# A change to a kernel

A Trainium2 kernel in raw Bass. Each change is traced through the code before it is run; then its result is given, and at the end why.

## The inputs

From the reference program:

~~~python
D_MODEL = 2048
BATCH = 1
SEQ = 256
DEPTH = 1
HEAD_DIM = 128
N_MIX_HEADS = D_MODEL // HEAD_DIM
NSA_HEADS = N_MIX_HEADS // 2
NSA_KV_GROUPS = 2
NSA_HPG = NSA_HEADS // NSA_KV_GROUPS
NSA_CMP_STRIDE = 16
NSA_CMP_LEN = 2 * NSA_CMP_STRIDE
NSA_SEL_BLOCK = 64
NSA_TOPN = 16
NSA_WINDOW = 512
NSA_FORCE_BONUS = 1.0e4
MOBA_HEADS = N_MIX_HEADS - NSA_HEADS
MOBA_BLOCK = 256
MOBA_TOPK = 3
Q_BLK = 64
MEM_LEN = 256
XA_HEADS = 4
XA_DIM = 128
PEER_HEADS = 8
PEER_NKEYS = 128
PEER_NEXPERTS = PEER_NKEYS * PEER_NKEYS
PEER_QDIM = 256
PEER_TOPK = 16
PEER_TOK_BLK = 128
DN_ALPHA = (2 * DEPTH) ** 0.25
DN_BETA = (8 * DEPTH) ** -0.25
LN_EPS = 1e-5
NSA_Q_COLS = NSA_HEADS * HEAD_DIM
NSA_KV_COLS = NSA_KV_GROUPS * HEAD_DIM
NSA_GATE_COLS = NSA_HEADS * 3
MOBA_COLS = MOBA_HEADS * HEAD_DIM
IN_SPLITS = [NSA_Q_COLS] + [NSA_KV_COLS] * 6 + [NSA_GATE_COLS] + [MOBA_COLS] * 3
IN_COLS = sum(IN_SPLITS)
kernel_name = 'nsa_moba_peer_deepnorm_hybrid'
def setup_inputs(seed: int = 0) -> dict:
    key = jax.random.key(seed)
    ks = jax.random.split(key, 24)
    nrm = lambda k, shape, s: jax.random.normal(k, shape, jnp.float32) * s
    L = DEPTH
    return {
        'x': nrm(ks[0], (BATCH, SEQ, D_MODEL), 1.0),
        'mem': nrm(ks[1], (BATCH, MEM_LEN, D_MODEL), 1.0),
        'w_in': nrm(ks[2], (L, D_MODEL, IN_COLS), D_MODEL ** -0.5),
        'cmp_pe_k': nrm(ks[3], (L, NSA_CMP_LEN, HEAD_DIM), 0.1),
        'cmp_w1_k': nrm(ks[4], (L, NSA_CMP_LEN, HEAD_DIM, HEAD_DIM), (NSA_CMP_LEN * HEAD_DIM) ** -0.5),
        'cmp_w2_k': nrm(ks[5], (L, HEAD_DIM, HEAD_DIM), HEAD_DIM ** -0.5),
        'cmp_pe_v': nrm(ks[6], (L, NSA_CMP_LEN, HEAD_DIM), 0.1),
        'cmp_w1_v': nrm(ks[7], (L, NSA_CMP_LEN, HEAD_DIM, HEAD_DIM), (NSA_CMP_LEN * HEAD_DIM) ** -0.5),
        'cmp_w2_v': nrm(ks[8], (L, HEAD_DIM, HEAD_DIM), HEAD_DIM ** -0.5),
        'w_out': nrm(ks[9], (L, NSA_Q_COLS + MOBA_COLS, D_MODEL), DN_BETA * (NSA_Q_COLS + MOBA_COLS) ** -0.5),
        'ln1_g': 1.0 + nrm(ks[10], (L, D_MODEL), 0.01),
        'ln1_b': nrm(ks[11], (L, D_MODEL), 0.01),
        'xa_wq': nrm(ks[12], (L, D_MODEL, XA_HEADS * XA_DIM), D_MODEL ** -0.5),
        'xa_wkv': nrm(ks[13], (L, D_MODEL, 2 * XA_HEADS * XA_DIM), D_MODEL ** -0.5),
        'xa_wo': nrm(ks[14], (L, XA_HEADS * XA_DIM, D_MODEL), DN_BETA * (XA_HEADS * XA_DIM) ** -0.5),
        'ln2_g': 1.0 + nrm(ks[15], (L, D_MODEL), 0.01),
        'ln2_b': nrm(ks[16], (L, D_MODEL), 0.01),
        'peer_wq': nrm(ks[17], (L, D_MODEL, PEER_HEADS * PEER_QDIM), D_MODEL ** -0.5),
        'peer_subkeys': nrm(ks[18], (L, PEER_HEADS, 2, PEER_NKEYS, PEER_QDIM // 2), (PEER_QDIM // 2) ** -0.5),
        'peer_u': nrm(ks[19], (L, PEER_NEXPERTS, D_MODEL), D_MODEL ** -0.5),
        'peer_v': nrm(ks[20], (L, PEER_NEXPERTS, D_MODEL), DN_BETA),
        'ln3_g': 1.0 + nrm(ks[21], (L, D_MODEL), 0.01),
        'ln3_b': nrm(ks[22], (L, D_MODEL), 0.01),
    }
def setup_inputs(seed=0):
    import zlib
    import numpy as np
    out = dict(_drawn_inputs(seed))
    spreads = {}
    factors = {'cmp_pe_k': 7.832, 'ln3_g': 5.529, 'ln3_b': 5.651}
    for name, (base, spread) in spreads.items():
        noise = np.random.default_rng([zlib.crc32(name.encode()), seed]).standard_normal(out[name].shape)
        drawn = base * np.exp(spread * noise) if base else spread * noise
        out[name] = __import__('jax').numpy.asarray(drawn.astype(out[name].dtype))
    for name, factor in factors.items():
        out[name] = (out[name] * factor).astype(out[name].dtype)
    return out
~~~

## The kernel

This version passes the check below. Parts that the changes do not touch are left out, as marked.

~~~python
from contextlib import ExitStack
import concourse.bass as bass
from concourse import mybir
F32 = mybir.dt.float32
F32R = mybir.dt.float32r
U32 = mybir.dt.uint32
ALU = mybir.AluOpType
ACT = mybir.ActivationFunctionType
AX_X = mybir.AxisListType.X
P = 128
T = 256
TT = T // P
D = 2048
KO = D // P
NQ = D // 512
HD = 128
NSA_H, MOBA_H, GROUPS = 8, 8, 2
CMP_STRIDE, CMP_LEN = 16, 32
N_CMP = T // CMP_STRIDE - 1
XA_H = 4
PEER_H, NKEYS, TOPK = 8, 128, 16
SCALE = float(HD) ** -0.5
ALPHA = 2.0 ** 0.25
EPS = 1e-5
MASKED = -1.0e30
TAKEN = -3.0e38
SLOPES = [2.0 ** (-(i + 1) / 2.0) for i in range(16)]
S_KC = 0
S_W1K = 8
S_NQ = 10
S_W1V = 18
S_GATE = 20
S_V = 21
S_MQK = 33
S_WOUT = 49
S_XK = 65
S_XV = 69
S_XQ = 73
S_XO = 77
S_PQ = 81
EARLY_G = 5
S_U0 = 97
S_V0 = S_U0 + 8 * EARLY_G
S_PEER = S_V0 + 8 * EARLY_G
GROUPS_P = 16
LATE_G = GROUPS_P - EARLY_G
PER_G = 16
N_SLOTS = S_PEER + LATE_G * PER_G
N_EARLY = 8 * EARLY_G
R = 4
AHEAD = R - 1
RP = 8
RV = 4
RH = 3
RL = 5
U_SPLIT = 8
PER_S = U_SPLIT + 8
ND = 192
NS = T - ND
PAIRS = PEER_H * TOPK
GATHERS = PAIRS * NS // P
BUFS = 3
N_NQ, N_GATE, N_MQK, N_XK, N_XQ, N_PQ, N_U = 8, 16, 17, 33, 37, 41, 57
B_KS, B_KW, B_NQ, B_MQ = 0, 2, 4, 12
A_X = 4
A_MIX = A_X + 4
A_MEM = A_MIX + 4
A_H1 = A_MEM + 8
A_XO = A_H1 + XA_H
A_H2 = A_XO + 8
PLAIN = (S_W1K, S_W1K + 1, S_W1V, S_W1V + 1)
UNITS = 24
DEEP = 3
QUAD = 4
STAGE_T = 16
SQ = STAGE_T // QUAD
N_STAGE = ND // STAGE_T
QUADS = ND // QUAD
WHILE_LOADING = 4
CHOICE_S = 8 * EARLY_G - QUADS // 4 - WHILE_LOADING
GELU_G = 8
GELU_I = 6
H2_AT = 31
V_FIRST = 5
IN_G, IN_LOADING, IN_V0, IN_LATE = 12, 2, 16, 10
IN_LATE_U = 6
class Steps:
    def __init__(self, eng, sem):
        self.eng, self.sem, self.n = eng, sem, 0
    def done(self, ins):
        ins.then_inc(self.sem, 1)
        self.n += 1
    def settle(self):
        self.eng.wait_ge(self.sem, self.n)
def build(nc, a):
    with ExitStack() as ctx:
        def sb(name, shape, dt=F32, c=ctx):
            return c.enter_context(nc.sbuf_tensor(name, shape, dt))
        def sem(name):
            return ctx.enter_context(nc.semaphore(name))
        bank = [ctx.enter_context(nc.psum_tensor(f"bank{i}", [P, 512], F32)) for i in range(8)]
# ... lines 102 to 123 left out
        with ExitStack() as c0:
            CW = T + 16
# ... lines 126 to 179 left out
        apair = sb("apair", [P, GATHERS])
        wpair = sb("wpair", [P, GATHERS])
# ... lines 182 to 194 left out
            subk = sb("subk", [P, 16, P], c=c3)
            sc = sb("sc", [P, 16, P], c=c3)
        with ExitStack() as c3:
            oh1 = sb("oh1", [P, 2, QUAD, P], c=c3)
            oh2 = sb("oh2", [P, 2, QUAD, P], c=c3)
        with ExitStack() as c3:
            w_split = sb("w_split", [P, 8, 2 * ND], F32R, c3)
            wt = sb("wt", [P, 2, ND], c=c3)
            cross = sb("cross", [P, 2, ND], c=c3)
            gbuf = sb("gbuf", [P, 2, N_STAGE, 4, STAGE_T], F32, c3)
            ga = sb("ga", [P, 2, ND], c=c3)
        SQUARES = [P, PEER_H, TOPK, TOPK]
        def early_chunk(k):
            flat = early[:].rearrange("p c t -> p (c t)")
            return flat[:, k * ND:(k + 1) * ND]
        def raw_slot(n):
            if n < N_EARLY:
                return experts[:, n % RP, :], x_part[n % RP], n // RP + 1
            if n < 2 * N_EARLY:
                m = n - N_EARLY
                return experts[:, m % RV, :], x_part[m % RV], N_EARLY // RP + m // RV + 1
            k = n - 2 * N_EARLY
            if k % RL < RV:
                return experts[:, k % RL, :], x_part[k % RL], N_EARLY // RP + N_EARLY // RV + k // RL + 1
            return late_raw[:], late_part, k // RL + 1
        def split_slot(m):
            if m < N_EARLY:
                return N_EARLY + m
            g, i = (m - N_EARLY) // PER_S, (m - N_EARLY) % PER_S
            return 2 * N_EARLY + PER_G * g + (i if i < U_SPLIT else i + 8 - U_SPLIT)
        def split_u(g, i):
            return N_EARLY + PER_S * (g - EARLY_G) + i
        def split_v(g, i):
            return N_EARLY + PER_S * (g - EARLY_G) + U_SPLIT + i
        def plain_u(g, i):
            return N_EARLY + (8 - U_SPLIT) * (g - EARLY_G) + i - U_SPLIT
        def split(m):
            slot = split_b[:] if m % RH == 0 else split_a[:, m % RH - 1]
            return slot[:, 0, :], slot[:, 1, :]
# ... lines 234 to 307 left out
        g_landed = [sem(f"g_landed{i}") for i in range(2)]
        wt_ready = sem("wt_ready")
        w_hi = sem("w_hi")
        w_ready = sem("w_ready")
# ... lines 312 to 314 left out
        cross_out = sem("cross_out")
        sum_out = sem("sum_out")
        ga_ready = sem("ga_ready")
# ... lines 318 to 331 left out
        row_used = sem("row_used")
        wpair_gelu = sem("wpair_gelu")
# ... lines 334 to 336 left out
        gdram = nc.dram_tensor("gate_matrix", (P, N_STAGE, P, STAGE_T), F32, kind="Internal").ap()
# ... lines 338 to 444 left out
        def _(pe):
            PASSES = ((0, 0), (0, 1), (1, 0))
# ... lines 447 to 478 left out
            def pair(m):
                return bank[2 + 2 * (m % 2)], bank[3 + 2 * (m % 2)]
# ... lines 481 to 484 left out
            def compress(kv):
                pe.wait_ge(blocks_ready, kv + 1)
                for half in range(2):
                    s = (S_W1K, S_W1V)[kv] + half
                    pe.wait_ge(landed[s % R], 16 * (s // R + 1))
                    for j in range(16):
                        l = 16 * half + j
                        last = pe.matmul(bank[6 + kv][:, 0:32], ring_raw[:, s % R, j * P:(j + 1) * P], blocks[:, l, :],
                                         start=(l == 0), stop=(l == CMP_LEN - 1))
                    last.then_inc(slots_done, 1)
# ... lines 495 to 536 left out
            def scores(u):
                qb, kb, _, _ = units[u]
                out = bank[4 + u % 2]
                pe.matmul(out[:, 0:P], qkT[:, qb, 0:P], qkT[:, kb, 0:P], start=True, stop=True)
                pe.matmul(out[:, P:384], qkT[:, qb, P:T], qkT[:, kb, :], start=True, stop=True).then_inc(s_ready, 1)
            def turn(u):
                pe.wait_ge(p_ready, 2 * (u + 1))
                if u >= 2:
                    pe.wait_ge(pt_out, u - 1)
                for i in range(3):
                    last = pe.transpose(bank[6 + u % 2][:, i * P:(i + 1) * P], z[:, u % DEEP, i * P:(i + 1) * P], ident[:])
                last.then_inc(pt_done, 1)
            def weigh(u):
# ... lines 550 to 561 left out
                pe.matmul(out[:, P:T], vN[:, 1, vcol:vcol + P], pT[:, u % 2, T:384], start=False, stop=True,
                          skip_group_check=True).then_inc(pv_done, 1)
            done = 0
            def moba_blocks(upto):
                nonlocal done
                while done < min(upto, 2 * MOBA_H):
                    pe.wait_ge(tb_out, N_MQK + done - 1)
                    block_slot(S_MQK + done, N_MQK + done)
                    done += 1
# ... lines 571 to 599 left out
            def turn_residual(kq, banks, ready):
                pe.wait_ge(ln_ready, ready)
                for t in range(TT):
                    for i in range(4):
                        k = 4 * kq + i
                        last = pe.transpose(bank[banks[t]][:, i * P:(i + 1) * P], hres[:, t, k * P:(k + 1) * P], ident[:])
                    last.then_inc(ht_done, 1)
# ... lines 607 to 649 left out
            for b in range(16):
                pe.wait_ge(tb_out, N_PQ + b - 1)
                block_slot(S_PQ + b, N_PQ + b, fresh=[A_XO + 2 * (q + 1) for q in range(4)] if b == 0 else None)
            pe.wait_ge(tb_out, N_U)
            pe.wait_ge(dve_nb, 16)
            pe.wait_ge(subk_landed, 16)
# ... lines 656 to 662 left out
            def early_slot(k, tiles=(0, KO)):
                if tiles[0] == 0:
                    pe.wait_ge(tb_out, N_U + k - 1)
                    pe.wait_ge(x_part[k % RP], 16 * (k // RP + 1))
                for ko in range(*tiles):
                    last = pe.matmul(bank[(N_U + k) % 2][:, 0:ND], experts[:, k % RP, ko * P:(ko + 1) * P], h2T[:, ko, :],
                                     start=(ko == 0), stop=(ko == KO - 1))
                if tiles[1] == KO:
                    last.then_inc(u_done, 1)
# ... lines 672 to 688 left out
                early_slot(CHOICE_S + n // 4, (4 * (n % 4), 4 * (n % 4) + 4))
            for k in range(8 * EARLY_G - WHILE_LOADING, 8 * EARLY_G):
                early_slot(k)
            def split_products(c, hi, lo, whole, j, first, final, fresh=False):
                rest = bank[C_BANK + j]
                pe.matmul(whole[:, :], w_split[:, c, 0:P], hi, start=first, stop=False, skip_group_check=True)
                pe.matmul(whole[:, :], w_split[:, c, 2 * P:3 * P], hi, start=False, stop=False, skip_group_check=True)
                pe.matmul(rest[:, :], w_split[:, c, P:2 * P], hi, start=fresh, stop=False, skip_group_check=True)
                pe.matmul(whole[:, :], w_split[:, c, 0:P], lo, start=False, stop=final, skip_group_check=True)
                return pe.matmul(rest[0:ND - P, :], w_split[:, c, P:ND], lo, start=False, stop=final, skip_group_check=True)
            pe.wait_ge(idx_out, 2)
            for c in range(N_EARLY):
                pe.wait_ge(w_ready, c + 1)
                pe.wait_ge(split_lo, c + 1)
                hi, lo = split(c)
                final = c == N_EARLY - 1
                for j in V0_LAST if final else V0_FIRST:
                    if c == 0 and j == 0:
                        pe.wait_ge(g_out, QUADS)
                    if c == 0 and j == 2:
                        pe.wait_ge(tb_out, N_U + N_EARLY)
                    cols = slice(j * 512, (j + 1) * 512)
                    last = split_products(c % 8, hi[:, cols], lo[:, cols], bank[V0_BANKS[j]], j, c == 0, final, c == 0)
# ... lines 712 to 714 left out
            def folded(j):
                pe.wait_ge(c_out, j + 1)
                if j >= 2:
                    pe.wait_ge(dve_nb, 16 + j - 1)
                cols = slice(j * 512, (j + 1) * 512)
                pe.matmul(bank[j % 2][:, :], fold[:, NS:NS + P], hrow[:, cols], start=True, stop=False)
                pe.matmul(bank[j % 2][:, :], fold[:, 0:P], accC[:, cols], start=False, stop=True).then_inc(back_ready, 1)
            def bank_free(g, i):
                if i < U_SPLIT:
                    pe.wait_ge(sum_out, U_SPLIT * (g - EARLY_G) + i + 1)
                else:
                    pe.wait_ge(tb_out, N_U + plain_u(g, i) + 1)
            for g in range(EARLY_G, GROUPS_P):
                for i in range(8):
# ... lines 729 to 755 left out
                for j in range(NQ):
                    pe.wait_ge(v_out, 4 + max(0, NQ * (g - EARLY_G) + j - 1))
                    for half in range(2):
# ... lines 759 to 761 left out
                        for c4 in range(4):
                            c = 4 * half + c4
                            if j == 0:
                                pe.wait_ge(w_ready, 8 * g + c + 1)
                            cols = slice(c4 * 512, (c4 + 1) * 512)
                            last = split_products(c, hi[:, cols], lo[:, cols], bank[2 + j % 2], j, c == 0, c == 7)
                        last.then_inc(split_used, 1)
                    if g == GROUPS_P - 1 and j:
                        if j == 1:
                            pe.wait_ge(row_used, 2 * GATHERS)
                            bank_free(g, 7)
                        folded(j - 1)
            folded(NQ - 1)
        @block.scalar
        def _(act):
            st = Steps(act, act_step)
            def high(s, lap=None):
                r, laps = s % R, 16 * (s // R + 1)
                act.wait_ge(landed[r], laps if lap is None else lap * (16 // R) + laps)
                if lap is not None:
                    act.wait_ge(slots_done, lap + (s - AHEAD))
                elif s >= R:
                    act.wait_ge(slots_done, s - AHEAD)
                n = 1 if s in PLAIN else 2048
                act.copy(ring_hi[:, r, 0:n], ring_raw[:, r, 0:n]).then_inc(hi_ready, 1)
            def deviation(n):
                act.wait_ge(var_ready, n)
                act.activation(rstd[:], rstd[:], ACT.Sqrt).then_inc(rstd_ready, 1)
            def rows_out(s, m, dst):
                act.wait_ge(slots_done, s + 1)
                for t in range(TT):
                    act.copy(dst(t), bank[2 + 2 * (m % 2) + t][:, :]).then_inc(act_nb, 1)
            def block_out(s, n, dst, scale=None, lap=None):
                act.wait_ge(slots_done, s + 1 if lap is None else lap + (s + 1))
                if scale is None:
                    ins = act.copy(dst, bank[n % 2][:, 0:T])
                else:
                    ins = act.mul(dst, bank[n % 2][:, 0:T], scale)
                ins.then_inc(tb_out, 1)
            for k in range(4):
                q = slice(4 * k, 4 * k + 4)
                act.wait_ge(x_landed[k], 16)
                act.copy(actT_hi[:, q, :], act_raw[:, q, :]).then_inc(act_hi, 1)
                c = slice(512 * k, 512 * k + 512)
                act.wait_ge(first_landed[k], 16)
                act.copy(ring_hi[:, 0, c], ring_raw[:, 0, c]).then_inc(first_hi if k < 3 else hi_ready, 1)
            for s in range(1, AHEAD):
                high(s)
# ... lines 810 to 814 left out
            def hidden(kv):
                act.wait_ge(slots_done, (S_W1K, S_W1V)[kv] + 2)
                act.activation(hidT[:, kv, :], bank[6 + kv][:, 0:32], ACT.Gelu_apprx_tanh).then_inc(hid_ready, 1)
            for s in range(S_W1K, S_NQ):
                high(s + AHEAD)
# ... lines 820 to 823 left out
            act.wait_ge(kc_psum, 1)
            act.copy(kcT[:], bank[6][:, 128:160]).then_inc(kc_ready, 1)
            for s in range(S_W1V, S_GATE):
                high(s + AHEAD)
# ... lines 828 to 843 left out
            for b in range(2):
                act.wait_ge(vc_psum, b + 1)
                act.copy(vcm[:, 4 * b:4 * b + 4, :].rearrange("p h d -> p (h d)"), bank[4 + b][:, :]).then_inc(vc_ready, 1)
            act.wait_ge(pct_psum, 1)
            act.copy(pcT[:], bank[7][:, 0:T]).then_inc(pct_ready, 1)
            units = causal_units()
            def exponentials(u):
                act.wait_ge(nm_ready, u + 1)
                for t, (c0, c1) in enumerate(((0, P), (P, 384))):
                    act.activation(z[:, u % DEEP, c0:c1], z[:, u % DEEP, c0:c1], ACT.Exp, bias=nm[:, u % DEEP, t:t + 1],
                                   accum_out=rs[:, u % DEEP, t:t + 1]).then_inc(e_done, 1)
            def turned_out(u):
                act.wait_ge(pt_done, u + 1)
                if u >= 2:
                    act.wait_ge(pv_done, u - 1)
                act.copy(pT[:, u % 2, :], bank[6 + u % 2][:, 0:384]).then_inc(pt_out, 1)
            def out_of_bank(u):
                h, i, kind = units[u][2], u // 3, u % 3
                if kind:
                    act.wait_ge(pv_done, u + 1)
                    act.copy(heads[:, h, :], bank[3 if kind == 2 else 2][:, 0:T]).then_inc(head_out, 1)
            done = 0
            def moba_blocks(upto):
                nonlocal done
                while done < min(upto, 2 * MOBA_H):
                    high(S_MQK + done + AHEAD)
                    block_out(S_MQK + done, N_MQK + done, qkT[:, B_MQ + done, :], SCALE if done % 2 == 0 else None)
                    done += 1
# ... lines 872 to 883 left out
            for k in range(4):
                q = slice(4 * k, 4 * k + 4)
                act.wait_ge(head_out, 16)
                act.copy(actT_hi[:, q, :], heads[:, q, :]).then_inc(act_hi, 1)
            for s in range(S_WOUT, S_XK):
                high(s + AHEAD)
                if s >= S_XK - 4:
# ... lines 891 to 893 left out
                    act.wait_ge(slots_done, s + 1)
                    act.copy(actT_hi[:, q, :], mem_raw[:, q, :]).then_inc(act_hi, 1)
            high(S_XK + AHEAD)
            deviation(1)
# ... lines 898 to 901 left out
            def residual_high(kq, first):
                for t in range(TT):
                    act.wait_ge(ht_done, first + 2 * kq + t + 1)
                    act.copy(actT_hi[:, 4 * kq:4 * kq + 4, t * P:(t + 1) * P],
                             bank[HT_BANKS[kq % 2][t]][:].rearrange("p (k t) -> p k t", k=4)).then_inc(act_hi, 1)
# ... lines 907 to 919 left out
            for h in range(XA_H):
                act.wait_ge(xt_done, h + 1)
                if h >= 2:
                    act.wait_ge(xo_done, h - 1)
                act.copy(xpT[:, h % 2, :], bank[6 + h % 2][:, :]).then_inc(xt_out, 1)
                act.wait_ge(xo_done, h + 1)
                act.copy(actT_hi[:, h, :], bank[h % 2][:, 0:T]).then_inc(act_hi, 1)
            for j in range(NQ):
                high(S_XO + j + AHEAD)
            deviation(2)
            act.wait_ge(slots_done, S_PQ)
            for q in range(4):
                for t, n in ((0, P), (1, ND - P)):
                    act.wait_ge(ht_done, 8 + 2 * q + t + 1)
                    turned = bank[HT_BANKS[q % 2][t]][:].rearrange("p (k t) -> p k t", k=4)
                    act.copy(actT_hi[:, 4 * q:4 * q + 4, t * P:(t + 1) * P], turned).then_inc(act_hi, 1)
                    act.copy(h2T[:, 4 * q:4 * q + 4, t * P:t * P + n], turned[:, :, 0:n]).then_inc(h2_ready, 1)
            for b in range(16):
                if b + AHEAD < 16:
# ... lines 939 to 941 left out
            for i in range(4):
                act.copy(sc[:, 4 * i:4 * i + 4, :].rearrange("p b k -> p (b k)"), bank[i][:, :]).then_inc(key_out, 1)
            def early_activation(k):
                act.wait_ge(u_done, k + 1)
                act.activation(early_chunk(k), bank[(N_U + k) % 2][:, 0:ND], ACT.Gelu_apprx_tanh).then_inc(tb_out, 1)
            for k in range(CHOICE_S):
                early_activation(k)
# ... lines 949 to 957 left out
            for n in range(QUADS):
# ... lines 959 to 965 left out
                if q4 == SQ - 1:
                    act.wait_ge(g_out, n + 1)
                    act.dma_start(gdram[:, sn], stage[:, b]).then_inc(stage_out[b], 16)
                if n % 4 == 3:
                    early_activation(CHOICE_S + n // 4)
            def load_gates(q):
                if q >= 2:
                    act.wait_ge(wt_ready, 4 * (q - 1))
                act.dma_start(gbuf[:, q % 2], gdram[:, :, 4 * q:4 * q + 4, :]).then_inc(g_landed[q % 2], 16)
            def split_high(m):
                tile, landing, count = raw_slot(split_slot(m))
                act.wait_ge(landing, 16 * count)
                if m >= RH:
                    act.wait_ge(split_used, m - RH + 1)
                elif m:
                    act.wait_ge(u_done, N_EARLY - 4 + 2 * m)
                act.copy(split(m)[0], tile).then_inc(split_hi, 1)
            def w_high(c):
                act.wait_ge(wt_ready, c + 1)
                if c >= 8:
                    act.wait_ge(split_used, c - 7 if c < N_EARLY else split_u(c // 8, 0))
                act.copy(w_split[:, c % 8, 0:ND], wt[:, c % 2, :]).then_inc(w_hi, 1)
                if c % 4 == 3 and c // 4 + 2 < 4 * 8:
                    load_gates(c // 4 + 2)
            early_activation(N_EARLY - WHILE_LOADING)
            for b in range(2):
                act.wait_ge(stage_out[b], 16 * (N_STAGE // 2))
            for q in range(2):
                load_gates(q)
            split_high(0)
            for k in range(N_EARLY - WHILE_LOADING + 1, N_EARLY):
                early_activation(k)
                if k >= N_EARLY - 2:
                    split_high(k - (N_EARLY - 2) + 1)
            w_high(0)
            w_high(1)
            for m in range(N_EARLY):
                if m + 2 < N_EARLY:
                    w_high(m + 2)
                if m == H2_AT:
                    act.wait_ge(wt_ready, 4 * 8)
                    for n in range(2):
                        k = slice(8 * n, 8 * n + 8)
                        act.copy(h2_split[:, k, 0, :], h2T[:, k, :]).then_inc(h2_hi, 1)
                split_high(m + RH)
            for g in range(EARLY_G, GROUPS_P):
                for i in range(8):
                    c = 8 * g + i
                    if i < U_SPLIT:
                        act.wait_ge(split_used, split_u(g, i) + 1)
                        act.copy(cross[:, i % 2, :], bank[(N_U + i) % 2][:, ND:2 * ND]).then_inc(cross_out, 1)
                    else:
                        act.wait_ge(u_done, plain_u(g, i) + 1)
                        act.wait_ge(wt_ready, c - 1)
                        act.activation(ga[:, i % 2, :], bank[(N_U + i) % 2][:, 0:ND], ACT.Gelu_apprx_tanh).then_inc(tb_out, 1)
                    if i:
                        w_high(c - 1)
                    if i + RH < U_SPLIT:
                        split_high(split_u(g, i + RH))
                    if V_FIRST <= i < V_FIRST + 2:
                        split_high(split_v(g, i - V_FIRST))
                    if i < U_SPLIT:
                        act.wait_ge(sum_out, U_SPLIT * (g - EARLY_G) + i + 1)
                        act.wait_ge(wt_ready, c - 1)
                        act.activation(ga[:, i % 2, :], cross[:, i % 2, :], ACT.Gelu_apprx_tanh).then_inc(ga_ready, 1)
                    if g == GELU_G and i == GELU_I:
                        act.wait_ge(row_used, GATHERS)
                        act.activation(wpair[:], apair[:], ACT.Gelu_apprx_tanh).then_inc(wpair_gelu, 1)
                w_high(8 * g + 7)
                split_high(split_v(g, 2))
                for i in range(8):
                    if i + RH < 8 or g < GROUPS_P - 1:
                        split_high(split_v(g, i + RH))
                    if g == GROUPS_P - 1 and i % 2:
                        act.wait_ge(split_used, split_v(g, i) + 1)
                        act.copy(accC[:, i // 2 * 512:(i // 2 + 1) * 512], bank[C_BANK + i // 2][:, :]).then_inc(c_out, 1)
            deviation(3)
        @block.vector
        def _(dve):
            st = Steps(dve, dve_step)
            def low(s, lap=None):
                r = s % R
                dve.wait_ge(hi_ready, s + 1 if lap is None else lap + (s + 1))
                n = 1 if s in PLAIN else 2048
                dve.tensor_tensor(ring_lo[:, r, 0:n], ring_raw[:, r, 0:n], ring_hi[:, r, 0:n].bitcast(F32),
                                  ALU.subtract).then_inc(lo_ready, 1)
            def part(ap, src):
                return dve.tensor_tensor(ap[1], src, ap[0].bitcast(F32), ALU.subtract)
            for k in range(4):
# ... lines 1055 to 1069 left out
            def blocks_sum(kv):
                dve.wait_ge(const_landed, 32)
                for g in range(GROUPS):
                    src = cmpT[:, 2 * kv + g, 0:CW]
                    windows = bass.AP(src.tensor, src.offset, [src.ap[0], [1, CMP_LEN], [CMP_STRIDE, 16]])
                    ins = dve.tensor_tensor(blocks[:, :, 16 * g:16 * g + 16], windows,
                                            pe_raw[:, kv, :].unsqueeze(2).broadcast_to([P, CMP_LEN, 16]), ALU.add)
                    st.done(ins)
                st.settle()
                dve.sem_inc(blocks_ready, 1)
# ... lines 1080 to 1113 left out
            st.settle()
            dve.tensor_tensor(thn(zc), thn(zc), wide(mc), ALU.subtract).then_inc(zc_ready, 1)
            low(S_V + 5 + AHEAD)
            dve.wait_ge(ec_ready, 1)
# ... lines 1118 to 1133 left out
            def biased(u):
                h = units[u][2]
                slope = SLOPES[2 * h] if h < NSA_H else SLOPES[2 * (h - NSA_H) + 1]
                dve.wait_ge(s_ready, u + 1)
                if u >= DEEP:
                    dve.wait_ge(pt_done, u - DEEP + 1)
                dve.scalar_tensor_tensor(out=z[:, u % DEEP, :], in0=dist[:], scalar=slope, in1=bank[4 + u % 2][:, 0:384],
                                         op0=ALU.mult, op1=ALU.add).then_inc(z_done, 1)
                dve.wait_ge(z_done, u + 1)
                for t, (c0, c1) in enumerate(((0, P), (P, 384))):
                    ins = dve.tensor_reduce(nm[:, u % DEEP, t:t + 1], z[:, u % DEEP, c0:c1], AX_X, ALU.max, negate=True)
                ins.then_inc(nm_ready, 1)
            def normed(u):
                h = units[u][2]
                dve.wait_ge(e_done, 2 * (u + 1))
                if u >= DEEP:
                    dve.wait_ge(p_ready, 2 * (u - DEEP + 1))
                ins = dve.reciprocal(rr[:, u % DEEP, :], rs[:, u % DEEP, :])
                if h < NSA_H:
                    st.done(ins)
                    st.settle()
                    ins = dve.tensor_tensor(rr[:, u % DEEP, :], rr[:, u % DEEP, :], gates[:, :, h, 1 + u % 3], ALU.mult)
                ins.then_inc(r_ready, 1)
            done = 0
            def moba_blocks(upto):
                nonlocal done
                while done < min(upto, 2 * MOBA_H):
                    low(S_MQK + done + AHEAD)
                    done += 1
# ... lines 1163 to 1172 left out
            def add_rows(s, bank0, j, scale, nb, stat):
                for t in range(TT):
                    h = hres[:, t, j * 512:(j + 1) * 512]
                    dve.scalar_tensor_tensor(out=h, in0=h, scalar=scale, in1=bank[bank0 + t][:, :], op0=ALU.mult,
                                             op1=ALU.add).then_inc(dve_nb, 1)
                if stat:
                    dve.wait_ge(dve_nb, nb)
                    for t in range(TT):
                        st.done(dve.bn_stats(stats[:, t, j, :], hres[:, t, j * 512:(j + 1) * 512]))
# ... lines 1182 to 1210 left out
            def add_folded(j):
                h = hres[:, 1, j * 512:(j + 1) * 512]
                dve.wait_ge(back_ready, j + 1)
                dve.scalar_tensor_tensor(out=h, in0=h, scalar=ALPHA, in1=bank[j % 2][:, :], op0=ALU.mult,
                                         op1=ALU.add).then_inc(dve_nb, 1)
                dve.wait_ge(dve_nb, 16 + j + 1)
                st.done(dve.bn_stats(stats[:, 1, j, :], h))
            def residual_low(kq, hi_first):
                for t in range(TT):
                    dve.wait_ge(act_hi, hi_first + 2 * kq + t + 1)
                    if hi_first == A_XO:
                        dve.wait_ge(h2_ready, 2 * kq + t + 1)
                    sl = (slice(None), slice(4 * kq, 4 * kq + 4), slice(t * P, (t + 1) * P))
                    part((actT_hi[sl], actT_lo[sl]),
                         bank[HT_BANKS[kq % 2][t]][:].rearrange("p (k t) -> p k t", k=4)).then_inc(act_lo, 1)
# ... lines 1226 to 1288 left out
            for t in (1, 0):
# ... lines 1290 to 1306 left out
                spread = lambda ap: ap.unsqueeze(2).broadcast_to([P, PEER_H, TOPK])
                dve.tensor_tensor(tv[:, t], tv[:, t], spread(gsum[:, t]), ALU.subtract).then_inc(tv_ready, 1)
                st.settle()
                indices = sif[:].rearrange("p (h c) k -> p h c k", c=2)
# ... lines 1311 to 1337 left out
            def gathered(n):
                b, k = n % BUFS, n % GATHERS
                if n == 0:
                    dve.wait_ge(hrow_landed, 32)
                if n == GATHERS:
                    dve.wait_ge(wpair_gelu, 1)
                    dve.wait_ge(gpair_landed, 32)
                    dve.tensor_tensor(wpair[:], wpair[:], gpair[:], ALU.mult).then_inc(wpair_ready, 1)
                    dve.wait_ge(wpair_ready, 1)
                    dve.wait_ge(row_used, GATHERS)
                dve.wait_ge(row_landed[b], 16 * (n // BUFS + 1))
                if n < GATHERS:
                    ins = dve.scalar_tensor_tensor(out=rows[:, b, :], in0=rows[:, b, :], scalar=1.0, in1=hrow[:], op0=ALU.mult,
                                                   op1=ALU.mult, accum_out=apair[:, k:k + 1])
                elif n == GATHERS:
                    ins = dve.tensor_scalar(hrow[:], rows[:, b, :], wpair[:, k:k + 1], None, ALU.mult)
                else:
                    dve.wait_ge(row_used, n)
                    ins = dve.scalar_tensor_tensor(out=hrow[:], in0=rows[:, b, :], scalar=wpair[:, k:k + 1], in1=hrow[:],
                                                   op0=ALU.mult, op1=ALU.add)
                ins.then_inc(row_used, 1)
            seen = 0
            def gathers(upto):
                nonlocal seen
                while seen < min(upto, 2 * GATHERS):
                    gathered(seen)
                    seen += 1
            dve.wait_ge(idx_out, 2)
            for n in range(QUADS):
                if n >= 2:
                    dve.wait_ge(g_mm, n - 1)
                for j in range(QUAD):
                    tok = n * QUAD + j
                    ins = dve.tensor_scalar(oh1[:, n % 2, j, :], iota_row[:], idxT[:, 0, tok:tok + 1], idxT[:, 2, tok:tok + 1],
                                            ALU.is_equal, ALU.mult)
                ins.then_inc(oh1_ready, 1)
                dve.tensor_tensor(oh2[:, n % 2], iota_row[:].unsqueeze(1).broadcast_to([P, QUAD, P]),
                                  idxT[:, 1, n * QUAD:(n + 1) * QUAD].unsqueeze(2).broadcast_to([P, QUAD, P]),
                                  ALU.is_equal).then_inc(oh2_ready, 1)
                gathers(IN_G * (n + 1) // QUADS)
            def split_low(m):
                hi, lo = split(m)
                dve.wait_ge(split_hi, m + 1)
                dve.tensor_tensor(lo, raw_slot(split_slot(m))[0], hi.bitcast(F32), ALU.subtract).then_inc(split_lo, 1)
            def gated(src, c):
                if c % 4 == 0:
                    dve.wait_ge(g_landed[c // 4 % 2], 16 * (c // 8 + 1))
                if c >= 2:
                    dve.wait_ge(w_ready, c - 1)
                staged = lambda ap: ap.rearrange("p (s t) -> p s t", s=N_STAGE)
                dve.tensor_tensor(staged(wt[:, c % 2, :]), staged(src), gbuf[:, c // 4 % 2, :, c % 4, :],
                                  ALU.mult).then_inc(wt_ready, 1)
            def w_low(c):
                dve.wait_ge(w_hi, c + 1)
                w, whole = w_split[:, c % 8, :], wt[:, c % 2, :]
                dve.tensor_tensor(w[:, ND:2 * P], whole[:, P:ND], w[:, P:ND].bitcast(F32), ALU.subtract)
                dve.tensor_tensor(w[:, 2 * P:3 * P], whole[:, 0:P], w[:, 0:P].bitcast(F32), ALU.subtract).then_inc(w_ready, 1)
            def gather_experts(g, j):
                cols = slice(j * 512, (j + 1) * 512)
                dve.wait_ge(split_used, split_v(g, 2 * j + 1) + 1)
                dve.wait_ge(v_out, 4 + max(0, NQ * (g - EARLY_G - 1) + j + 1))
                dve.tensor_tensor(hres[:, 0, cols], hres[:, 0, cols], bank[2 + j % 2][:, :], ALU.add).then_inc(v_out, 1)
            gathers(IN_G + IN_LOADING // 2)
            split_low(0)
            gathers(IN_G + IN_LOADING)
            split_low(1)
            for c in range(2):
                dve.wait_ge(tb_out, N_U + c + 1)
                gated(early_chunk(c), c)
            for c in range(2):
                w_low(c)
            for m in range(N_EARLY):
                c = m + 2
                if c < N_EARLY:
                    dve.wait_ge(tb_out, N_U + c + 1)
                    gated(early_chunk(c), c)
                split_low(c)
                if c < N_EARLY:
                    w_low(c)
                if m == H2_AT + 1:
                    for n in range(2):
                        k = slice(8 * n, 8 * n + 8)
                        dve.wait_ge(h2_hi, n + 1)
# ... lines 1421 to 1424 left out
                    dve.wait_ge(v_bank, n + 1)
                else:
                    dve.wait_ge(split_used, N_EARLY)
                h = hres[:, 0, j * 512:(j + 1) * 512]
                dve.scalar_tensor_tensor(out=h, in0=h, scalar=ALPHA, in1=bank[V0_BANKS[j]][:, :], op0=ALU.mult,
                                         op1=ALU.add).then_inc(v_out, 1)
            split_low(N_EARLY + 2)
            for g in range(EARLY_G, GROUPS_P):
                before = IN_G + IN_LOADING + IN_V0 + IN_LATE * (g - EARLY_G)
                last_group = g == GROUPS_P - 1
                for i in range(8):
                    c = 8 * g + i
                    if i < U_SPLIT:
                        dve.wait_ge(cross_out, U_SPLIT * (g - EARLY_G) + i + 1)
                        dve.tensor_tensor(cross[:, i % 2, :], cross[:, i % 2, :], bank[(N_U + i) % 2][:, 0:ND],
                                          ALU.add).then_inc(sum_out, 1)
                    if 0 < i <= U_SPLIT:
                        dve.wait_ge(ga_ready, U_SPLIT * (g - EARLY_G) + i)
                        gated(ga[:, (i - 1) % 2, :], c - 1)
                    if 1 < i <= U_SPLIT + 1:
                        w_low(c - 2)
                    if i >= U_SPLIT:
                        dve.wait_ge(tb_out, N_U + plain_u(g, i) + 1)
                        gated(ga[:, i % 2, :], c)
                    if i > U_SPLIT:
# ... lines 1450 to 1455 left out
                if U_SPLIT == 8:
                    dve.wait_ge(ga_ready, 8 * (g - EARLY_G) + 8)
                    gated(ga[:, 1, :], 8 * g + 7)
                    w_low(8 * g + 6)
# ... lines 1460 to 1475 left out
HT_BANKS = ((6, 7), (2, 3))
# ... lines 1477 to 1479 left out
C_BANK = 4
def causal_units():
    units = []
    for h in range(NSA_H):
        g = h // (NSA_H // GROUPS)
        units.append((B_NQ + h, B_KS + g, h, g * HD))
        units.append((B_NQ + h, B_KW + g, h, 256 + g * HD))
        units.append((B_MQ + 2 * h, B_MQ + 2 * h + 1, NSA_H + h, 512 + h * HD))
    return units
# ... lines 1489 to 1491 left out
    def columns(w):
        n = w.shape[1] // P
        return w.reshape(KO, P, n, P).transpose(2, 1, 0, 3).reshape(n, P, KO * P)
    def rows(w):
        q, n = w.shape[0] // 512, w.shape[1] // 512
        return w.reshape(q, 4, P, n, 512).transpose(3, 0, 2, 1, 4).reshape(n * q, P, 2048)
# ... lines 1498 to 1536 left out
def kernel(**inputs):
    import concourse.bacc as bacc
    from concourse.bass_utils import run_bass_kernel_spmd
    nc = bacc.Bacc("TRN2", target_bir_lowering=False, num_devices=1)
    arrays = lay_out(inputs)
    aps = {n: nc.dram_tensor(f"in_{n}", v.shape, F32, kind="ExternalInput").ap() for n, v in arrays.items()}
    aps["out"] = nc.dram_tensor("out", (T, D), F32, kind="ExternalOutput").ap()
    build(nc, aps)
    r = run_bass_kernel_spmd(nc, [{f"in_{n}": v for n, v in arrays.items()}], core_ids=[0])
    return r.results[0]["out"].reshape(1, T, D)
~~~

## The check

Each version is built for the chip and then run in the instruction-level simulator with its race detector on. The run must end, and the outputs must be finite and agree with the reference within bounds. A version can fail by a data race, a semaphore race, a deadlock, NaN or inf, wrong values, a read of memory that it has not written, or a refusal by the build. The simulator fills memory that was never written with NaN and refuses most reads of bytes that still belong to an earlier tile. The race detector takes semaphore waits and drains, with what follows from them, as order. Queue order serves between TensorE's matmuls and transposes, except in the row-tile case below; on another engine it does not order a compute instruction's write after an earlier compute instruction's read, whatever the distance. It also counts as data races, when nothing orders them, two engines on one PSUM bank and 32-partition quadrant, reads included; two matmuls from different row tiles of one tiling mode into one bank and quadrant; and two Pool instructions in which different Q7 cores both read or both write the same 16 partitions, the cores being counted from each operand's start partition. A wait on an engine's compute instruction covers its earlier compute instructions. Most reads of SBUF or PSUM bytes last written under another tensor's name are refused, padding included.

## Change 1, to the kernel above

~~~diff
--- before.py
+++ after.py
@@ -82,8 +82,9 @@
 GELU_I = 6
 H2_AT = 31
 V_FIRST = 5
-IN_G, IN_LOADING, IN_V0, IN_LATE = 12, 2, 16, 10
-IN_LATE_U = 6
+IN_CHOICE = 8
+IN_G, IN_LOADING, IN_V0, IN_LATE = 20, 2, 16, 9
+IN_LATE_U = 3
 class Steps:
     def __init__(self, eng, sem):
         self.eng, self.sem, self.n = eng, sem, 0
@@ -198,10 +199,9 @@
             oh1 = sb("oh1", [P, 2, QUAD, P], c=c3)
             oh2 = sb("oh2", [P, 2, QUAD, P], c=c3)
         with ExitStack() as c3:
-            w_split = sb("w_split", [P, 8, 2 * ND], F32R, c3)
+            w_split = sb("w_split", [P, 8, 2 * ND + NS], F32R, c3)
             wt = sb("wt", [P, 2, ND], c=c3)
-            cross = sb("cross", [P, 2, ND], c=c3)
-            gbuf = sb("gbuf", [P, 2, N_STAGE, 4, STAGE_T], F32, c3)
+            gbuf = sb("gbuf", [P, 2, N_STAGE, 8, STAGE_T], F32, c3)
             ga = sb("ga", [P, 2, ND], c=c3)
         SQUARES = [P, PEER_H, TOPK, TOPK]
         def early_chunk(k):
@@ -692,8 +692,8 @@
             def split_products(c, hi, lo, whole, j, first, final, fresh=False):
                 rest = bank[C_BANK + j]
                 pe.matmul(whole[:, :], w_split[:, c, 0:P], hi, start=first, stop=False, skip_group_check=True)
-                pe.matmul(whole[:, :], w_split[:, c, 2 * P:3 * P], hi, start=False, stop=False, skip_group_check=True)
-                pe.matmul(rest[:, :], w_split[:, c, P:2 * P], hi, start=fresh, stop=False, skip_group_check=True)
+                pe.matmul(whole[:, :], w_split[:, c, ND:ND + P], hi, start=False, stop=False, skip_group_check=True)
+                pe.matmul(rest[:, :], w_split[:, c, ND + P:ND + 2 * P], hi, start=fresh, stop=False, skip_group_check=True)
                 pe.matmul(whole[:, :], w_split[:, c, 0:P], lo, start=False, stop=final, skip_group_check=True)
                 return pe.matmul(rest[0:ND - P, :], w_split[:, c, P:ND], lo, start=False, stop=final, skip_group_check=True)
             pe.wait_ge(idx_out, 2)
@@ -970,8 +970,8 @@
                     early_activation(CHOICE_S + n // 4)
             def load_gates(q):
                 if q >= 2:
-                    act.wait_ge(wt_ready, 4 * (q - 1))
-                act.dma_start(gbuf[:, q % 2], gdram[:, :, 4 * q:4 * q + 4, :]).then_inc(g_landed[q % 2], 16)
+                    act.wait_ge(wt_ready, 8 * (q - 1))
+                act.dma_start(gbuf[:, q % 2], gdram[:, :, 8 * q:8 * q + 8, :]).then_inc(g_landed[q % 2], 16)
             def split_high(m):
                 tile, landing, count = raw_slot(split_slot(m))
                 act.wait_ge(landing, 16 * count)
@@ -984,9 +984,10 @@
                 act.wait_ge(wt_ready, c + 1)
                 if c >= 8:
                     act.wait_ge(split_used, c - 7 if c < N_EARLY else split_u(c // 8, 0))
+                act.copy(w_split[:, c % 8, 2 * ND:2 * ND + NS], wt[:, c % 2, P:ND])
                 act.copy(w_split[:, c % 8, 0:ND], wt[:, c % 2, :]).then_inc(w_hi, 1)
-                if c % 4 == 3 and c // 4 + 2 < 4 * 8:
-                    load_gates(c // 4 + 2)
+                if c % 8 == 7 and c // 8 + 2 < GROUPS_P:
+                    load_gates(c // 8 + 2)
             early_activation(N_EARLY - WHILE_LOADING)
             for b in range(2):
                 act.wait_ge(stage_out[b], 16 * (N_STAGE // 2))
@@ -995,10 +996,11 @@
             split_high(0)
             for k in range(N_EARLY - WHILE_LOADING + 1, N_EARLY):
                 early_activation(k)
+                if k == N_EARLY - 2:
+                    w_high(0)
+                    w_high(1)
                 if k >= N_EARLY - 2:
                     split_high(k - (N_EARLY - 2) + 1)
-            w_high(0)
-            w_high(1)
             for m in range(N_EARLY):
                 if m + 2 < N_EARLY:
                     w_high(m + 2)
@@ -1013,7 +1015,8 @@
                     c = 8 * g + i
                     if i < U_SPLIT:
                         act.wait_ge(split_used, split_u(g, i) + 1)
-                        act.copy(cross[:, i % 2, :], bank[(N_U + i) % 2][:, ND:2 * ND]).then_inc(cross_out, 1)
+                        act.wait_ge(wt_ready, c - 1)
+                        act.copy(ga[:, i % 2, :], bank[(N_U + i) % 2][:, ND:2 * ND]).then_inc(cross_out, 1)
                     else:
                         act.wait_ge(u_done, plain_u(g, i) + 1)
                         act.wait_ge(wt_ready, c - 1)
@@ -1026,8 +1029,7 @@
                         split_high(split_v(g, i - V_FIRST))
                     if i < U_SPLIT:
                         act.wait_ge(sum_out, U_SPLIT * (g - EARLY_G) + i + 1)
-                        act.wait_ge(wt_ready, c - 1)
-                        act.activation(ga[:, i % 2, :], cross[:, i % 2, :], ACT.Gelu_apprx_tanh).then_inc(ga_ready, 1)
+                        act.activation(ga[:, i % 2, :], ga[:, i % 2, :], ACT.Gelu_apprx_tanh).then_inc(ga_ready, 1)
                     if g == GELU_G and i == GELU_I:
                         act.wait_ge(row_used, GATHERS)
                         act.activation(wpair[:], apair[:], ACT.Gelu_apprx_tanh).then_inc(wpair_gelu, 1)
@@ -1362,6 +1364,7 @@
                 while seen < min(upto, 2 * GATHERS):
                     gathered(seen)
                     seen += 1
+            gathers(IN_CHOICE)
             dve.wait_ge(idx_out, 2)
             for n in range(QUADS):
                 if n >= 2:
@@ -1374,24 +1377,23 @@
                 dve.tensor_tensor(oh2[:, n % 2], iota_row[:].unsqueeze(1).broadcast_to([P, QUAD, P]),
                                   idxT[:, 1, n * QUAD:(n + 1) * QUAD].unsqueeze(2).broadcast_to([P, QUAD, P]),
                                   ALU.is_equal).then_inc(oh2_ready, 1)
-                gathers(IN_G * (n + 1) // QUADS)
+                gathers(IN_CHOICE + (IN_G - IN_CHOICE) * (n + 1) // QUADS)
             def split_low(m):
                 hi, lo = split(m)
                 dve.wait_ge(split_hi, m + 1)
                 dve.tensor_tensor(lo, raw_slot(split_slot(m))[0], hi.bitcast(F32), ALU.subtract).then_inc(split_lo, 1)
             def gated(src, c):
-                if c % 4 == 0:
-                    dve.wait_ge(g_landed[c // 4 % 2], 16 * (c // 8 + 1))
+                if c % 8 == 0:
+                    dve.wait_ge(g_landed[c // 8 % 2], 16 * (c // 16 + 1))
                 if c >= 2:
                     dve.wait_ge(w_ready, c - 1)
                 staged = lambda ap: ap.rearrange("p (s t) -> p s t", s=N_STAGE)
-                dve.tensor_tensor(staged(wt[:, c % 2, :]), staged(src), gbuf[:, c // 4 % 2, :, c % 4, :],
+                dve.tensor_tensor(staged(wt[:, c % 2, :]), staged(src), gbuf[:, c // 8 % 2, :, c % 8, :],
                                   ALU.mult).then_inc(wt_ready, 1)
             def w_low(c):
                 dve.wait_ge(w_hi, c + 1)
                 w, whole = w_split[:, c % 8, :], wt[:, c % 2, :]
-                dve.tensor_tensor(w[:, ND:2 * P], whole[:, P:ND], w[:, P:ND].bitcast(F32), ALU.subtract)
-                dve.tensor_tensor(w[:, 2 * P:3 * P], whole[:, 0:P], w[:, 0:P].bitcast(F32), ALU.subtract).then_inc(w_ready, 1)
+                dve.tensor_tensor(w[:, ND:2 * ND], whole, w[:, 0:ND].bitcast(F32), ALU.subtract).then_inc(w_ready, 1)
             def gather_experts(g, j):
                 cols = slice(j * 512, (j + 1) * 512)
                 dve.wait_ge(split_used, split_v(g, 2 * j + 1) + 1)
@@ -1400,18 +1402,19 @@
             gathers(IN_G + IN_LOADING // 2)
             split_low(0)
             gathers(IN_G + IN_LOADING)
-            split_low(1)
             for c in range(2):
                 dve.wait_ge(tb_out, N_U + c + 1)
                 gated(early_chunk(c), c)
             for c in range(2):
                 w_low(c)
+            split_low(1)
             for m in range(N_EARLY):
                 c = m + 2
                 if c < N_EARLY:
                     dve.wait_ge(tb_out, N_U + c + 1)
                     gated(early_chunk(c), c)
-                split_low(c)
+                if m < N_EARLY - 1:
+                    split_low(c)
                 if c < N_EARLY:
                     w_low(c)
                 if m == H2_AT + 1:
@@ -1428,6 +1431,8 @@
                 h = hres[:, 0, j * 512:(j + 1) * 512]
                 dve.scalar_tensor_tensor(out=h, in0=h, scalar=ALPHA, in1=bank[V0_BANKS[j]][:, :], op0=ALU.mult,
                                          op1=ALU.add).then_inc(v_out, 1)
+                if n == 1:
+                    split_low(N_EARLY + 1)
             split_low(N_EARLY + 2)
             for g in range(EARLY_G, GROUPS_P):
                 before = IN_G + IN_LOADING + IN_V0 + IN_LATE * (g - EARLY_G)
@@ -1436,7 +1441,7 @@
                     c = 8 * g + i
                     if i < U_SPLIT:
                         dve.wait_ge(cross_out, U_SPLIT * (g - EARLY_G) + i + 1)
-                        dve.tensor_tensor(cross[:, i % 2, :], cross[:, i % 2, :], bank[(N_U + i) % 2][:, 0:ND],
+                        dve.tensor_tensor(ga[:, i % 2, :], ga[:, i % 2, :], bank[(N_U + i) % 2][:, 0:ND],
                                           ALU.add).then_inc(sum_out, 1)
                     if 0 < i <= U_SPLIT:
                         dve.wait_ge(ga_ready, U_SPLIT * (g - EARLY_G) + i)
~~~

### Trace

1. Hunks in order.
 - Constants: `IN_CHOICE = 8` added; `IN_G` 12→20, `IN_LATE` 10→9, `IN_LATE_U` 6→3. `GELU_G = 8` and `GELU_I = 6` stay.
 - Buffers: `w_split` 384→448 columns, `cross` removed, `gbuf` holds 8 chunks per half instead of 4.
 - PE: two stationary slices in `split_products` move.
 - ACT: `load_gates` moves 8 chunks; `w_high` makes an extra copy; `w_high(0)` and `w_high(1)` move up; `cross` becomes `ga`, and its `wt_ready` wait moves up.
 - DVE: `gathers(IN_CHOICE)` goes before the `idx_out` wait; `gated` indexes by 8; `w_low` is one subtract; `split_low` 1 and 41 move; the sum is made in `ga`.

2. Is the new weight layout right? ND=192, NS=64. Columns 0:192 hold hi, 192:384 hold lo, 384:448 hold hi of tokens 128..191. `whole` takes 0:128 (hi) and 192:320 (lo of tokens 0..127), as before. `rest` takes 320:448: lo of tokens 128..191 on rows 0..63, then hi on rows 64..127. Previously the halves were swapped. The last product adds hi·lo to rows 0..63. The total over both halves is the same three products. `fold[:, 0:P]` must add both halves; its contents are left out, and a fold adding both is indifferent to the swap.

3. Are the `w_split` bytes ordered? The extra `act.copy` has no increment, but the next copy carries `w_hi`; a wait on that covers the earlier ACT instruction. `w_low(c)` waits `w_hi` c+1, writes 192:384 and increments `w_ready`; PE waits `w_ready` c+1. Reuse at c=8 waits `split_used` 1 and at c=40 waits `split_u(5,0)`=40, before both copies. `gated(c)` rewrites `wt[c%2]` after `w_ready` c-1, meaning `w_low(c-2)`, which followed both ACT reads. The writes are made through the F32R tensor and shapes match at 192. Ordered.

4. Do the gate loads keep count? q=0 and q=1 load at the start. `w_high(7)` loads q=2, waiting `wt_ready` 8, so chunks 0..7 have been read. `gated(16)` waits `g_landed[0]` at 16*(1+1)=32. A middle one: c=63 loads q=9 after `wt_ready` 64, and chunk 72 waits `g_landed[1]` at 16*5=80. The last is c=111, q=15, slice 120:128, and chunk 120 waits `g_landed[1]` at 128. Exactly 16 loads. Nothing is missing here.

5. Does `cross` folded into `ga` race? At chunk c ACT waits `wt_ready` c-1, so `gated(c-2)`, the last reader of `ga[i%2]`, is done. DVE adds after `cross_out`, ACT applies Gelu after `sum_out`, `gated` follows `ga_ready`. At g=5, i=2: `wt_ready` 41 needs `gated(40)`, done by DVE at i=1 after `ga_ready` 1, which ACT gave at i=0. The earlier wait makes no cycle.

6. Do the moved `w_high(0)` and `w_high(1)` block? They follow `early_activation(38)` and wait `wt_ready` 1 and 2. `gated(0)` needs `tb_out` N_U+1 and `g_landed[0]` 16, both supplied already. `w_low(0)` and `w_low(1)` get `w_hi` 1 and 2; `split_low(1)` then needs `split_hi` 2, whose ACT copy waits `u_done` 38. PE's `early_slot(39)` waits `tb_out` N_U+38, given at k=37. `split_low` runs 0, 1, 2..40, then 41 at n==1 and 42: each once, in order. That part proceeds. The writes over the older `oh1`/`oh2` bytes follow `u_done` of chunk 36, later in PE order than the gate products.

7. Space: last scope goes from 12288+1536+1536+6144+1536=23040 bytes to 14336+1536+12288+1536=29696, up 6656 bytes. The rest of the allocation is left out, so no total can be formed.

8. Can `gathers(8)` before `idx_out` hang? It needs `hrow_landed` 32 and `row_landed` for rows 0..7. The Pool's issue loop is left out; no printed line makes those rows depend on a DVE instruction after `idx_out`. This stays open but has no printed cycle.

9. Do the new gather targets still meet the Gelu of `apair`? GATHERS = 128*64//128 = 64. In `gathered`, n==64 does `dve.wait_ge(wpair_gelu, 1)`. The only printed increment is on ACT at `g == GELU_G and i == GELU_I`, chunk (8, 6), after `act.wait_ge(row_used, GATHERS)`.
 Old `before` = 30+10*(g-5): g=5:30, g=7:50, g=8:60, g=9:70. The 65th gather (n=64) falls inside group 8, and a spread of `IN_LATE_U`=6 over eight steps gives 64 at i=5 and 65 at i=6. That matches `GELU_I = 6`.
 New `before` = 20+2+16+9*(g-5): g=5:38, g=6:47, g=7:56, g=8:65, g=15:128.
 So the running total due when group 8 begins is 65, which includes n=64.

10. Follow it. The calls using `before` are in left-out lines, so their exact spot is not visible. If the share of group 7 is completed in group 7 (56+9=65), DVE reaches `gathered(64)` there. If it is left to group 8, any target from `before` at i=0 is already at least 65. Either way DVE stops at `wpair_gelu` 1 before handling i=6.
 ACT in group 8 waits for `sum_out` at `U_SPLIT * (g - EARLY_G) + i + 1`: 25 at i=0 and 31 at i=6. Those come from DVE's add at the same i, which is behind the stuck gather. ACT cannot reach `act.activation(wpair...)`. Pool waits for nothing that can release either, and PE soon lacks `w_ready` and `sum_out`.
 Could a cap save it? `gathers` caps only at `2 * GATHERS`. A cap at 64 in a left-out call is possible but none is printed.

11. Is the end reached otherwise? `before` at g=15 is 128, covering PE's `row_used` 128. The counts close apart from step 9.

12. Weighing: layout, gates, `ga` and the moved calls close on printed waits. The one finding is that the retuned shares put the 65th gather ahead of chunk (8, 6), whose ACT instruction is the sole source of `wpair_gelu`. DVE would wait for ACT and ACT for DVE's `sum_out`, independent of timing. The remaining doubt is the left-out placement of the calls. The forecast is a deadlock around the boundary of groups 7 and 8.

Verdict before the run: it deadlocks (chance of passing: 27 in 100).

### Result

The version deadlocked.

~~~text
DeadlockException: Deadlock detected!
simulate(): machine quiescent with 6 timeline(s) still parked — deadlock:
  Core 0: DVE waits for ACT, ACT waits for DVE.
  Core 0: DVE is stuck at I-17315 (EventSemaphore, just before kernel.py:1347): wpair_gelu (Sem216) is 0 and must be >= 1. ACT I-14367 (Activation, kernel.py:1035) would add 1, but comes 49 instructions after I-14293, where ACT is stuck.
  Core 0: ACT is stuck at I-14293 (Activation, kernel.py:1032): sum_out (Sem190) is 24 and must be >= 25. DVE I-17322 (TensorTensor, kernel.py:1444) would add 1, but comes 4 instructions after I-17315, where DVE is stuck; 63 more instructions would add to it.
  Core 0: PE is stuck at I-9117 (EventSemaphore, just before kernel.py:744): sum_out (Sem190) is 24 and must be >= 25. DVE I-17322 (TensorTensor, kernel.py:1444) would add 1, but comes 4 instructions after I-17315, where DVE is stuck; 63 more instructions would add to it.
  Core 0: SP is stuck at I-520 (DMACopy, kernel.py:374): split_lo (Sem193) is 91 and must be >= 92. DVE I-17324 (TensorTensor, kernel.py:1384) would add 1, but comes 5 instructions after I-17315, where DVE is stuck; 124 more instructions would add to it.
  Core 0: PL is stuck at I-1161 (RegisterMove, just before kernel.py:439): row_used (Sem215) is 64 and must be >= 65. DVE I-17320 (TensorScalarPtr, kernel.py:1355) would add 1, but comes 3 instructions after I-17315, where DVE is stuck; 63 more instructions would add to it.
~~~

## Trying a fix

Steps 9 and 10 found it. The message fixes the place: DVE lacks `wpair_gelu` 1 with `row_used` at 64; ACT, at chunk (8, 0), lacks `sum_out` 25. The Gelu must precede that wait, where its own `row_used` 64 is already met; the new shares stay.

~~~diff
--- before.py
+++ after.py
@@ -80,5 +80,5 @@
 CHOICE_S = 8 * EARLY_G - QUADS // 4 - WHILE_LOADING
 GELU_G = 8
-GELU_I = 6
+GELU_I = 0
 H2_AT = 31
 V_FIRST = 5
@@ -1028,10 +1028,10 @@
                     if V_FIRST <= i < V_FIRST + 2:
                         split_high(split_v(g, i - V_FIRST))
+                    if g == GELU_G and i == GELU_I:
+                        act.wait_ge(row_used, GATHERS)
+                        act.activation(wpair[:], apair[:], ACT.Gelu_apprx_tanh).then_inc(wpair_gelu, 1)
                     if i < U_SPLIT:
                         act.wait_ge(sum_out, U_SPLIT * (g - EARLY_G) + i + 1)
                         act.activation(ga[:, i % 2, :], ga[:, i % 2, :], ACT.Gelu_apprx_tanh).then_inc(ga_ready, 1)
-                    if g == GELU_G and i == GELU_I:
-                        act.wait_ge(row_used, GATHERS)
-                        act.activation(wpair[:], apair[:], ACT.Gelu_apprx_tanh).then_inc(wpair_gelu, 1)
                 w_high(8 * g + 7)
                 split_high(split_v(g, 2))
~~~

ACT stood at the `sum_out` wait with `row_used` already 64, so the moved Gelu can run there and release gather 64, then the add that gives `sum_out` 25. All 64 `apair` columns are complete and later gathers write none. No count or space changes. The main risk is a fault in groups 8 to 15 that the deadlock hid, such as the left-out source of `gpair_landed` or the final values. Chance of passing: 80 in 100.

The patched version passed the check.

The run confirms that the cycle is gone and that neither risk named before the run, the source of `gpair_landed` or the final values, came true in the simulator; the patched version was not run on a chip. The patch cures the fault and keeps every share of the change. Lowering the totals before group 8 might mend it too, but only if `row_used` 64 is still reached by chunk (8, 6); that rests on left-out calls.

## Why change 1 failed

The deciding rule comes from the code: an engine's wait must not precede, on that engine, the work on which the awaited increment depends. Before the change the running total entering group 8 was 60, short of the item that waits, so DVE still made the adds that carried ACT to the Gelu. The semaphores on a chip follow the same cycle, so it would hang too (not run).

The trace in hindsight. The forecast was right. Step 9 decided it, and step 10 followed it to the right wait.

Those two steps hold. Recounted and confirmed: 29696 and 23040 bytes in step 7, 16 gate loads in step 4, 64 gathers in step 9, 128 at g=15 in step 11.

The old spread in step 9 (64 at i=5, 65 at i=6) assumed how left-out lines use `IN_LATE_U`. The exact call in step 10 and the Pool loop in steps 8 and 10 were also unseen. The first result settles that no cap at 64 saved it, and that `gathers(8)` before `idx_out` does not hang, since DVE finished its adds of group 7.

The patched version passed with the rest of the change in place. So the space left open in step 7 suffices, and the halves swapped in step 2 add up to values within the bounds.

To carry over. When a change retunes how many work items an engine interleaves per group, recompute from the running totals where the item that waits on another engine's one-off result now falls, and check that it still comes after all the work on its own engine that the other engine needs to produce that result.
